# Regrouping of the modulation columns, the start-up order of normalising and transposing x, and the work plan of the first phase

A Trainium2 kernel in Tile, reviewed for correctness before it was run.

## The reference

~~~python
import jax, jax.numpy as jnp
from jax import lax
import numpy as np
D_MODEL = 2048
BATCH = 1
SEQ = 256
DEPTH = 1
N_MIXERS = 2
EXPAND = 2
BRANCH_WIDTH = EXPAND * D_MODEL
SC_WIDTH = 3
LRU_CONV_WIDTH = 4
LRU_HEAD_DIM = 256
LRU_HEADS = BRANCH_WIDTH // LRU_HEAD_DIM
RGLRU_C = 8.0
N_CONV_LAYERS = (DEPTH + 1) // N_MIXERS
N_LRU_LAYERS = DEPTH // N_MIXERS
EPS = 1e-6
kernel_name = "hybrid_shortconv_rglru_adaln"
def rmsnorm(x, g):
    xf = x.astype(jnp.float32)
    y = xf * lax.rsqrt(jnp.mean(xf * xf, axis=-1, keepdims=True) + EPS)
    return (y * g.astype(jnp.float32)).astype(x.dtype)
def adaln(h, c, w, b):
    mod = jnp.einsum('bd,df->bf', jax.nn.silu(c), w) + b
    shift, scale, gate = jnp.split(mod, 3, axis=-1)
    h = h * (1.0 + scale[:, None, :]) + shift[:, None, :]
    return h, gate
def causal_depthwise_conv(u, w):
    width, e = w.shape
    rhs = w[:, None, :].astype(u.dtype)
    return lax.conv_general_dilated(
        u, rhs, window_strides=(1,), padding=[(width - 1, 0)],
        dimension_numbers=('NWC', 'WIO', 'NWC'), feature_group_count=e)
def short_conv_mixer(h, w_in, conv_w, w_out):
    proj = jnp.einsum('bsd,de->bse', h, w_in)
    b_gate, c_gate, v, g = jnp.split(proj, 4, axis=-1)
    u = causal_depthwise_conv(c_gate * v, conv_w)
    y = b_gate * u * jax.nn.silu(g)
    return jnp.einsum('bse,ed->bsd', y, w_out)
def _linear_recurrence_combine(left, right):
    a_l, b_l = left
    a_r, b_r = right
    return a_l * a_r, a_r * b_l + b_r
def rglru_mixer(h, w_in, conv_w, conv_b, w_a, b_a, w_x, b_x, lam, w_out):
    proj = jnp.einsum('bsd,de->bse', h, w_in)
    v, g = jnp.split(proj, 2, axis=-1)
    v = causal_depthwise_conv(v, conv_w) + conv_b
    bsz, seq, e = v.shape
    n_heads, head_dim = w_a.shape[0], w_a.shape[1]
    vh = v.reshape(bsz, seq, n_heads, head_dim)
    r = jax.nn.sigmoid(jnp.einsum('bshi,hij->bshj', vh, w_a) + b_a).reshape(bsz, seq, e)
    i = jax.nn.sigmoid(jnp.einsum('bshi,hij->bshj', vh, w_x) + b_x).reshape(bsz, seq, e)
    log_a = -RGLRU_C * r.astype(jnp.float32) * jax.nn.softplus(-lam.astype(jnp.float32))
    a = jnp.exp(log_a)
    norm_mult = jnp.sqrt(-jnp.expm1(2.0 * log_a))
    b = norm_mult * (i * v).astype(jnp.float32)
    _, hs = lax.associative_scan(_linear_recurrence_combine, (a, b), axis=1)
    y = hs.astype(h.dtype) * jax.nn.silu(g)
    return jnp.einsum('bse,ed->bsd', y, w_out)
def setup_inputs(seed: int = 0) -> dict:
    key = jax.random.key(seed)
    ks = jax.random.split(key, 24)
    D, E, H, Dh = D_MODEL, BRANCH_WIDTH, LRU_HEADS, LRU_HEAD_DIM
    nA, nB = N_CONV_LAYERS, N_LRU_LAYERS
    f32 = jnp.float32
    n = lambda k, shape, s: jax.random.normal(k, shape, f32) * s
    x = jax.random.normal(ks[0], (BATCH, SEQ, D), f32)
    c = jax.random.normal(ks[1], (BATCH, D), f32)
    norm_g = 1.0 + n(ks[2], (DEPTH, D), 0.02)
    ada_w = n(ks[3], (DEPTH, D, 3 * D), 0.5 * D ** -0.5)
    ada_b = n(ks[4], (DEPTH, 3 * D), 0.02)
    sc_w_in = n(ks[5], (nA, D, 4 * E), D ** -0.5)
    sc_conv_w = n(ks[6], (nA, SC_WIDTH, E), SC_WIDTH ** -0.5)
    sc_w_out = n(ks[7], (nA, E, D), E ** -0.5)
    lru_w_in = n(ks[8], (nB, D, 2 * E), D ** -0.5)
    lru_conv_w = n(ks[9], (nB, LRU_CONV_WIDTH, E), LRU_CONV_WIDTH ** -0.5)
    lru_conv_b = n(ks[10], (nB, E), 0.02)
    lru_w_a = n(ks[11], (nB, H, Dh, Dh), Dh ** -0.5)
    lru_b_a = n(ks[12], (nB, H, Dh), 0.02)
    lru_w_x = n(ks[13], (nB, H, Dh, Dh), Dh ** -0.5)
    lru_b_x = n(ks[14], (nB, H, Dh), 0.02)
    a_pow_c = jax.random.uniform(ks[15], (nB, E), f32, minval=0.9, maxval=0.999)
    a0 = a_pow_c ** (1.0 / RGLRU_C)
    lru_lambda = jnp.log(a0) - jnp.log1p(-a0)
    lru_w_out = n(ks[16], (nB, E, D), E ** -0.5)
    final_g = 1.0 + n(ks[17], (D,), 0.02)
    return {
        "x": x, "c": c, "norm_g": norm_g, "ada_w": ada_w, "ada_b": ada_b,
        "sc_w_in": sc_w_in, "sc_conv_w": sc_conv_w, "sc_w_out": sc_w_out,
        "lru_w_in": lru_w_in, "lru_conv_w": lru_conv_w, "lru_conv_b": lru_conv_b,
        "lru_w_a": lru_w_a, "lru_b_a": lru_b_a, "lru_w_x": lru_w_x, "lru_b_x": lru_b_x,
        "lru_lambda": lru_lambda, "lru_w_out": lru_w_out, "final_g": final_g,
    }
def reference(x, c, norm_g, ada_w, ada_b, sc_w_in, sc_conv_w, sc_w_out,
              lru_w_in, lru_conv_w, lru_conv_b, lru_w_a, lru_b_a, lru_w_x, lru_b_x,
              lru_lambda, lru_w_out, final_g):
    for layer in range(DEPTH):
        j = layer // N_MIXERS
        h = rmsnorm(x, norm_g[layer])
        h, gate = adaln(h, c, ada_w[layer], ada_b[layer])
        if layer % N_MIXERS == 0:
            y = short_conv_mixer(h, sc_w_in[j], sc_conv_w[j], sc_w_out[j])
        else:
            y = rglru_mixer(h, lru_w_in[j], lru_conv_w[j], lru_conv_b[j],
                            lru_w_a[j], lru_b_a[j], lru_w_x[j], lru_b_x[j],
                            lru_lambda[j], lru_w_out[j])
        x = x + gate[:, None, :] * y
    return rmsnorm(x, final_g)
_drawn_inputs = setup_inputs
def setup_inputs(seed=0):
    import zlib
    import numpy as np
    out = dict(_drawn_inputs(seed))
    spreads = {}
    factors = {'norm_g': 5.944, 'ada_b': 2.767, 'final_g': 2.829}
    for name, (base, spread) in spreads.items():
        noise = np.random.default_rng([zlib.crc32(name.encode()), seed]).standard_normal(out[name].shape)
        drawn = base * np.exp(spread * noise) if base else spread * noise
        out[name] = __import__('jax').numpy.asarray(drawn.astype(out[name].dtype))
    for name, factor in factors.items():
        out[name] = (out[name] * factor).astype(out[name].dtype)
    return out
~~~

## The kernel before

This version passed the check below.

~~~python
from contextlib import ExitStack, contextmanager
import concourse.bass as bass
import concourse.tile as tile
from concourse import mybir
from concourse._compat import with_exitstack
from concourse.masks import make_identity
F32 = mybir.dt.float32
F32R = mybir.dt.float32r
AF = mybir.ActivationFunctionType
ALU = mybir.AluOpType
P = 128
D = 2048
E = 4096
T = 256
KT = D // P
NCT = E // P
TT = T // P
EPS = 1e-6
CT = 4
NCH = 4
NS = CT * NCH
ADA = [2] * 8
QUARTERS = (1, 2, 3, 0)
SLOT = 2048
ASLOT = 1024
NSLOT = KT // CT + 4 * NCH
LOAD = 0.19
ALOAD = 1.55
PRODUCTS = 0.343
VBLOCK = 0.143
VPIECE = 1.5
VSUM = 1.22
SBLOCK = 0.119
SCOPY = 1.03
SSEED = 2.05
WLAG = 6.0
ALAG = 9.0
WAHEAD = 14.0
AAHEAD = 6.0
def plan():
    steps, ready = [], [0.0] * ADA[0]
    done = {}
    pieces = [(sum(ADA[:g]), nk, i) for g, nk in enumerate(ADA) if g for i in range(4 * nk)]
    load, pe, dve, act = 0.0, 4.0, 0.0, 0.0
    burst = SLOT // P
    def ada():
        nonlocal load, dve
        k0, nk, i = pieces.pop(0)
        steps.append(("ada", k0, nk, i))
        load = max(load, dve - AAHEAD) + ALOAD
        dve = max(dve, load + 2.0) + VPIECE
        if i == 4 * nk - 1:
            ready.extend([dve + ALAG] * nk)
    def products(n, need):
        nonlocal load, pe, dve, act
        load = max(load, pe - WAHEAD)
        pe = max(pe, need, load + min(n, burst) * LOAD + WLAG) + n * PRODUCTS
        load += n * LOAD
        act = max(act, load + 2.0) + n * SBLOCK
        dve = max(dve, load + 2.0) + n * VBLOCK
    def fill():
        while pieces and max(load, dve - AAHEAD) + ALOAD + burst * LOAD + WLAG < pe:
            ada()
    order = [(ch, q) for ch in range(NCH) for q in QUARTERS]
    new = list(order)
    while new or any(k < KT for k in done.values()):
        fill()
        hi = sum(r <= pe for r in ready)
        if new:
            p = new.pop(0)
            done[p] = 0
        else:
            old = [p for p in order if done[p] < KT]
            p = old[0] if hi == KT else min(old, key=lambda p: done[p])
            while hi == done[p]:
                while len(ready) == hi:
                    ada()
                pe = max(pe, ready[hi])
                hi = sum(r <= pe for r in ready)
        products((hi - done[p]) * CT, ready[hi - 1])
        seed = done[p] > 0 and act < dve
        if done[p] == 0:
            act += SCOPY
        elif seed:
            act += SSEED
        else:
            dve += VSUM
        steps.append(("mm", *p, done[p], hi, seed))
        done[p] = hi
    while pieces:
        ada()
    return steps
@with_exitstack
def short_conv_layer(ctx: ExitStack, tc: tile.TileContext, x, c, norm_g, ada_w, ada_b, w_in, conv_w, w_out, final_g, out):
    nc = tc.nc
    PSUM = bass.MemoryType.PSUM
    line = ctx.enter_context(tc.tile_pool(name="line", bufs=1, side="right"))
    line.tile([P, 56], F32, tag="line", name="line")
    const = ctx.enter_context(tc.tile_pool(name="const", bufs=1))
    const.tile([P, 48], F32, tag="line0", name="line0")
    adap = ctx.enter_context(tc.tile_pool(name="adap", bufs=2))
    wpool = ctx.enter_context(tc.tile_pool(name="wpool", bufs=2))
    psum = ctx.enter_context(tc.tile_pool(name="psum", bufs=3, space=PSUM))
    hpool = ctx.enter_context(tc.tile_pool(name="hpool", bufs=1, side="right"))
    line2 = ctx.enter_context(tc.tile_pool(name="line2", bufs=1, side="right"))
    line2.tile([P, 48], F32, tag="line2", name="line2")
    slots = ctx.enter_context(tc.tile_pool(name="slots", bufs=NSLOT, side="right"))
    def slot(shape, name, dtype=F32):
        return slots.tile(shape, dtype, tag="slot", name=name)
    def raw_tile(name):
        return wpool.tile([P, SLOT], F32, tag="raw", name=name, bufs=3)
    after = mybir.DependencyInfo(mybir.DependencyClass.NoSync, mybir.DependencyReason.DATA)
    @contextmanager
    def in_order():
        traced = nc.cur_bb.bb.instructions
        n = len(traced)
        yield
        last = {}
        for ins in list(traced[n:]):
            if ins.engine in last:
                tc.add_manual_dep(ins, last[ins.engine], after, reason="in order")
            last[ins.engine] = ins.name
        ended.update(last)
    @contextmanager
    def behind(last):
        traced = nc.cur_bb.bb.instructions
        n = len(traced)
        yield
        for ins in list(traced[n:]):
            if ins.engine in last:
                tc.add_manual_dep(ins, last[ins.engine], after, reason="behind")
    @contextmanager
    def later(n):
        now = tc.cur_priority
        tc.cur_priority = now + n
        yield
        tc.cur_priority = now
    def first_load(raw, k):
        col = QUARTERS[0] * E
        nc.sync.dma_start(raw[:, k * CT * P : (k + 1) * CT * P], w_in[0, k * P : (k + 1) * P, col : col + CT * P])
    ended = {}
    pinned = ctx.enter_context(ExitStack())
    pinned.enter_context(in_order())
    rows1 = const.tile([80, P], F32, tag="rows1", name="rows1")
    rows2 = const.tile([96, P], F32, tag="rows2", name="rows2")
    HX = D // 2
    GIVE = 300
    LEAD = 80
    IDLE = 6
    ON_PE = (3, 7, 10, 11, 13, 15)
    xt = [[slot([P, HX], f"x{t}{dh}") for dh in range(2)] for t in range(TT)]
    nc.scalar.dma_start(rows1[64:80, :], c.rearrange("o (k p) -> (o k) p", p=P))
    for t in range(TT):
        for dh in range(2):
            nc.sync.dma_start(xt[t][dh], x[t * P : (t + 1) * P, dh * HX : (dh + 1) * HX])
    nc.scalar.dma_start(rows1[0:16, :], norm_g.rearrange("o (k p) -> (o k) p", p=P))
    nc.scalar.dma_start(rows1[16:64, :], ada_b.rearrange("o (k p) -> (o k) p", p=P))
    adas = ada_w[0].rearrange("(k p) (s f) -> p k s f", p=P, s=3)
    NK0 = ADA[0]
    first_ada = []
    for n, (j, kk) in enumerate(((0, 4), (4, 4), (8, 4), (12, 2), (14, 1), (15, 1))):
        at = wpool.tile([P, SLOT], F32, tag=("lo", "hi")[n % 2], name="at0", bufs=3)[:, : kk * 2 * NK0 * P]
        at = at.rearrange("p (k s f) -> p k s f", k=kk, s=2)
        if n == 0:
            wpool.tile([P, 32], F32, tag="line3", name="line3", bufs=1)
        for s in range(2):
            nc.sync.dma_start(at[:, :, s, :], adas[:, j : j + kk, s, 0 : NK0 * P])
        first_ada.extend(at[:, i] for i in range(kk))
    raw0 = raw_tile("raw0")
    for k in range(NK0):
        first_load(raw0, k)
    ident = const.tile([P, P], F32, tag="ident", name="ident")
    make_identity(nc, ident)
    ones = const.tile([P, P], F32, tag="ones", name="ones")
    nc.vector.memset(ones, 1.0)
    eps_t = const.tile([P, 1], F32, tag="eps", name="eps_t")
    nc.vector.memset(eps_t, EPS)
    vec = const.tile([P, 64], F32, tag="vec", name="vec")
    cw = const.tile([P, 96], F32, tag="cw", name="cw")
    silu_c = const.tile([P, KT], F32, tag="silu", name="silu_c")
    def turn(rows, lo, n, dst):
        tp = psum.tile([P, 512], F32, tag="sm", name="tp_v", bufs=2)[:, : n - lo]
        nc.tensor.transpose(tp, rows[lo:n, :], ident[lo:n, lo:n])
        if dst is not None:
            nc.vector.tensor_copy(dst, tp)
        return tp
    def idle(n):
        for _ in range(n):
            nc.tensor.matmul(tp_idle, ident, ones[:, 0:1].to_broadcast([P, 512]), start=True, stop=True)
    warm = const.tile([P, 1], F32, tag="warm", name="warm")
    tp_idle = psum.tile([P, 512], F32, tag="sm", name="tp_idle", bufs=2)
    silu = nc.scalar.activation(silu_c, turn(rows1, 64, 80, None), AF.Silu)
    root = nc.scalar.activation(warm, eps_t, AF.Sqrt)
    tc.add_manual_dep(root.ins, silu.ins.name, after, reason="one change of table")
    tp_v = turn(rows1, 0, 64, None)
    gT = vec[:, 0:KT]
    bias = vec[:, KT : 3 * KT].rearrange("p (s k) -> p s k", s=2)
    idle(IDLE)
    ssq = const.tile([P, 2, TT], F32, tag="ssq", name="ssq")
    rstd = const.tile([P, TT], F32, tag="rstd", name="rstd")
    junk = hpool.tile([P, TT, HX], F32, tag="big", name="junk")
    for t in range(TT):
        for dh in range(2):
            if t == 0:
                sq = nc.scalar.activation(junk[:, t], xt[t][dh], AF.Square, accum_out=ssq[:, dh, t : t + 1])
                tc.add_manual_dep(sq.ins, root.ins.name, after, reason="one change of table")
            else:
                nc.vector.scalar_tensor_tensor(
                    out=junk[:, t], in0=xt[t][dh], scalar=1.0, in1=xt[t][dh], op0=ALU.mult, op1=ALU.mult,
                    accum_out=ssq[:, dh, t : t + 1],
                )
    nc.vector.tensor_copy(vec, tp_v)
    nc.vector.tensor_scalar_add(bias[:, 1], bias[:, 1], 1.0)
    nc.vector.tensor_tensor(out=rstd, in0=ssq[:, 0, :], in1=ssq[:, 1, :], op=ALU.add)
    nc.scalar.activation(rstd, rstd, AF.Sqrt, bias=eps_t, scale=1.0 / D)
    nc.vector.reciprocal(rstd, rstd)
    hT = hpool.tile([P, KT, 2 * T], F32R, tag="big", name="hT")
    hh_ = hT[:, :, 0:T]
    hl_ = hT[:, :, T : 2 * T]
    xs = [slot([P, CT, T], f"xs{j}") for j in range(KT // CT)]
    def turn_x(j):
        tp = psum.tile([P, CT, T], F32, tag="mm", name="tp_x")
        for i in range(CT):
            for t in range(TT):
                c0 = (j * CT + i) % 8 * P
                nc.tensor.transpose(tp[:, i, t * P : (t + 1) * P], xt[t][j // 2][:, c0 : c0 + P], ident)
        return tp
    def keep_x(j, tp):
        for i in range(CT):
            k = j * CT + i
            nc.scalar.activation(xs[j][:, i], tp[:, i], AF.Copy, scale=gT[:, k : k + 1])
    mod = const.tile([P, 2, KT], F32, tag="mod", name="mod")
    def modulate(k0, nk, sums):
        ks = slice(k0, k0 + nk)
        sums = sums.rearrange("p (s k) -> p s k", s=2)
        nc.vector.tensor_tensor(out=mod[:, :, ks], in0=sums, in1=bias[:, :, ks], op=ALU.add)
        for k in range(k0, k0 + nk):
            hf = xs[k // CT][:, k % CT, :]
            nc.scalar.activation(hh_[:, k], hf, AF.Identity, bias=mod[:, 0, k : k + 1], scale=mod[:, 1, k : k + 1])
            nc.vector.tensor_scalar(
                out=hf, in0=hf, scalar1=mod[:, 1, k : k + 1], scalar2=mod[:, 0, k : k + 1], op0=ALU.mult, op1=ALU.add
            )
            nc.vector.tensor_tensor(out=hl_[:, k], in0=hf, in1=hh_[:, k].bitcast(F32), op=ALU.subtract)
    def hi_tile():
        return wpool.tile([P, SLOT], F32R, tag="hi", name="hi", bufs=3)
    def lo_tile(lo_tag="lo"):
        return wpool.tile([P, SLOT], F32R, tag=lo_tag, name="lo", bufs=3)
    def split_hi(raw, n, hi=None):
        hi = hi_tile() if hi is None else hi
        nc.scalar.copy(hi[:, :n], raw[:, :n])
        return hi
    def split_lo(raw, n, hi, lo_tag="lo", lo=None):
        lo = lo_tile(lo_tag) if lo is None else lo
        nc.vector.tensor_tensor(out=lo[:, :n], in0=raw[:, :n], in1=hi[:, :n].bitcast(F32), op=ALU.subtract)
        return hi, lo
    HALF = SLOT // 2
    other_half = [None]
    def places(n):
        if n <= HALF and other_half[0]:
            tiles, other_half[0] = other_half[0], None
            return [b[:, HALF:SLOT] for b in tiles]
        tiles = raw_tile("raw_s"), hi_tile(), lo_tile()
        other_half[0] = tiles if n <= HALF else None
        return tiles
    def split(raw, n, lo_tag="lo"):
        return split_lo(raw, n, split_hi(raw, n), lo_tag)
    sums0 = psum.tile([P, 512], F32, tag="sm", name="sum0", bufs=2)
    gv0 = adap.tile([P, 2, 2 * P], F32, tag="gv", name="gv0")[:, :, 0 : NK0 * P]
    for dh in range(2):
        for t in range(TT):
            nc.scalar.activation(xt[t][dh], xt[t][dh], AF.Copy, scale=rstd[:, t : t + 1])
    for j in range(2):
        keep_x(j, turn_x(j))
    def sum0(k, rows, col, halves=(0, 1)):
        for o in range(2 * NK0):
            if o // NK0 in halves:
                nc.tensor.matmul(
                    sums0[:, o * P : (o + 1) * P], rows[:, o // NK0, (o % NK0) * P : (o % NK0 + 1) * P],
                    col.to_broadcast([P, P]),
                    start=k == ON_PE[0] and o == 0, stop=k is None, skip_group_check=True,
                )
    for k in range(KT):
        c_k = silu_c[:, k : k + 1]
        at, gv = first_ada[k], gv0
        if k in ON_PE:
            if k == 10:
                keep_x(2, turn_x(2))
            sum0(k, at, c_k, (0,) if k == KT - 1 else (0, 1))
            if k < KT - 1:
                continue
            at, gv = at[:, 1], gv0[:, 1]
        if k == 0:
            nc.vector.tensor_scalar_mul(gv, at, c_k)
        else:
            nc.vector.scalar_tensor_tensor(out=gv, in0=at, scalar=c_k, in1=gv, op0=ALU.mult, op1=ALU.add)
    for half in range(2):
        sum0(None, gv0, ones[:, 0:1], (half,))
    pieces0 = [split(raw0[:, 0 : CT * P], CT * P)]
    hi0 = [split_hi(raw0[:, k * CT * P : (k + 1) * CT * P], CT * P) for k in range(1, NK0)]
    modulate(0, NK0, sums0.rearrange("p (o f) -> p o f", o=2 * NK0)[:, :, 0])
    tp_3 = turn_x(3)
    pinned.close()
    with behind(ended):
        keep_x(3, tp_3)
        for k in range(1, NK0):
            pieces0.append(split_lo(raw0[:, k * CT * P : (k + 1) * CT * P], CT * P, hi0[k - 1]))
    def conv(ct, u, cv):
        nc.scalar.activation(u, cv, AF.Copy, scale=cw[:, 64 + ct : 65 + ct])
        nc.vector.scalar_tensor_tensor(
            out=u[:, 1:T], in0=cv[:, 0 : T - 1], scalar=cw[:, 32 + ct : 33 + ct], in1=u[:, 1:T], op0=ALU.mult, op1=ALU.add
        )
        nc.vector.scalar_tensor_tensor(
            out=u[:, 2:T], in0=cv[:, 0 : T - 2], scalar=cw[:, ct : ct + 1], in1=u[:, 2:T], op0=ALU.mult, op1=ALU.add
        )
    def split_y(dst, y):
        nc.scalar.copy(dst[:, :, 0, :], y)
        nc.vector.tensor_tensor(out=dst[:, :, 1, :], in0=y, in1=dst[:, :, 0, :].bitcast(F32), op=ALU.subtract)
    acc = {}
    sums = {}
    def ada_piece(k0, nk, piece):
        w = nk * P
        kk = ASLOT // (2 * w)
        if piece == 0:
            sums[k0] = adap.tile([P, 2, 2 * P], F32, tag="gv", name="gv")
        gv = sums[k0][:, :, 0:w]
        j = piece * kk
        at = adap.tile([P, ASLOT], F32, tag="at", name="at", bufs=4)
        at4 = at.rearrange("p (k s f) -> p k s f", k=kk, s=2)
        for s in range(2):
            nc.sync.dma_start(at4[:, :, s, :], adas[:, j : j + kk, s, k0 * P : k0 * P + w])
        with later(GIVE):
            ada_sums(j, kk, at4, gv)
        if j + kk == KT:
            with later(-LEAD):
                ada_done(k0, nk, gv)
    def ada_sums(j, kk, at4, gv):
        for i in range(kk):
            c_k = silu_c[:, j + i : j + i + 1]
            if j + i == 0:
                with behind(ended):
                    nc.vector.tensor_scalar_mul(gv, at4[:, i], c_k)
            else:
                nc.vector.scalar_tensor_tensor(out=gv, in0=at4[:, i], scalar=c_k, in1=gv, op0=ALU.mult, op1=ALU.add)
    def ada_done(k0, nk, gv):
        tp = psum.tile([P, 4, P], F32, tag="sm", name="tp_g", bufs=2)
        gs = const.tile([P, 4], F32, tag="gs", name="gs", bufs=2)
        for o in range(2 * nk):
            nc.tensor.transpose(tp[:, o, :], gv[:, o // nk, (o % nk) * P : (o % nk + 1) * P], ident)
        nc.vector.reduce_sum(gs[:, 0 : 2 * nk], tp[:, 0 : 2 * nk, :], axis=mybir.AxisListType.X)
        modulate(k0, nk, gs[:, 0 : 2 * nk])
    opener = [None]
    def product(dst, hi, lo, k, i, begins, left, ends):
        w, h = ((hi, hh_), (hi, hl_), (lo, hh_))[i]
        mm = last_mm[0] = nc.tensor.matmul(dst, w, h[:, k], start=begins and left, stop=ends, skip_group_check=True)
        if begins and left:
            opener[0] = mm
        elif begins:
            tc.add_manual_dep(mm.ins, opener[0].ins.name, after, reason="the bank's flags are cleared first")
    def chunk_products(bank, hi, lo, o0, k, k0, k1, seed=False, late=False):
        begins = k == k0 and not seed
        terms = [(m, i) for i in (0, 2, 1) for m in range(CT)] if late else [(m, i) for m in range(CT) for i in range(3)]
        for m, i in terms:
            o = slice(o0 + m * P, o0 + (m + 1) * P)
            product(bank[:, m, :], hi[:, o], lo[:, o], k, i, begins and i == 0, m % 2 == 0, k == k1 - 1 and (m, i) == terms[-1])
    last_mm = [None]
    def keep(ch, q, k0, bank, seed=False):
        if k0 == 0 or seed:
            if k0 == 0:
                acc[ch, q] = slot([P, CT, T], f"acc{ch}{q}")
            nc.scalar.copy(acc[ch, q], bank)
        else:
            nc.vector.tensor_tensor(out=acc[ch, q], in0=bank, in1=acc[ch, q], op=ALU.add)
    def part(ch, q, k0, k1, seed):
        col = q * E + ch * CT * P
        step = SLOT // (CT * P)
        first = k0
        bank = psum.tile([P, CT, T], F32, tag="mm", name="mm_s")
        if seed:
            nc.scalar.copy(bank, acc[ch, q])
        if pieces0:
            for k in range(NK0):
                chunk_products(bank, *pieces0[k], 0, k, k0, k1, late=True)
            pieces0.clear()
            k0 = NK0
        for s0 in range(k0, k1, step):
            sk = min(step, k1 - s0)
            n = sk * CT * P
            raw, hi, lo = places(n)
            nc.sync.dma_start(
                raw[:, :n].rearrange("p (k f) -> p k f", k=sk),
                w_in[0, s0 * P : (s0 + sk) * P, col : col + CT * P].rearrange("(k p) f -> p k f", p=P),
            )
            with behind(ended if len(acc) < 3 else {}):
                split_lo(raw, n, split_hi(raw, n, hi), lo=lo)
            for i in range(sk):
                chunk_products(bank, hi, lo, i * CT * P, s0 + i, k0, k1, seed)
        keep(ch, q, first, bank, seed)
    ys = []
    def mixed(ch):
        for h in range(0, CT, 2):
            cq, vq, gq, bq = (acc[ch, q][:, h : h + 2, :] for q in QUARTERS)
            nc.vector.tensor_tensor(out=cq, in0=cq, in1=vq, op=ALU.mult)
            nc.scalar.activation(gq, gq, AF.Silu)
            for j in range(2):
                conv(ch * CT + h + j, vq[:, j, :], cq[:, j, :])
            nc.vector.tensor_tensor(out=gq, in0=gq, in1=bq, op=ALU.mult)
            nc.vector.tensor_tensor(out=vq, in0=vq, in1=gq, op=ALU.mult)
            ys.append(slot([P, 2, 2, T], f"y{len(ys)}", F32R))
            split_y(ys[-1], vq)
    LATER = (10, 14)
    whole = [0] * NCH
    for kind, *step in plan():
        if kind == "ada":
            ada_piece(*step)
        else:
            ch, k1 = step[0], step[3]
            part(*step)
            if step[2] == 0 and len(acc) in LATER:
                with tc.issue_after(last_mm[0].ins), behind(ended):
                    if len(acc) == LATER[0]:
                        nc.sync.dma_start(rows2[:, :], conv_w.rearrange("w (k p) -> (w k) p", p=P))
                    else:
                        turn(rows2, 0, 96, cw)
            whole[ch] += k1 == KT
            if k1 == KT and whole[ch] == 4:
                mixed(ch)
    ys.extend(slot([P, 2, 2, T], f"y{j}", F32R) for j in range(len(ys), NCT // 2))
    gates = [slot([P, 2, 512], f"gate{j}") for j in range(2)]
    zs = [slot([P, 2, 2, T], f"z{j}") for j in range(2)]
    for j in range(2):
        nc.sync.dma_start(
            gates[j].rearrange("p a f -> p (a f)"),
            ada_b[0:1, 2 * D + j * 1024 : 2 * D + (j + 1) * 1024].partition_broadcast(P),
        )
    def gate(dc):
        return gates[dc // 2][:, dc % 2, :]
    gate_todo = [(dc, j) for dc in range(4) for j in range(0, KT, 2)]
    gacc = [None]
    def gate_piece():
        if not gate_todo:
            return
        dc, j = gate_todo.pop(0)
        at = adap.tile([P, ASLOT], F32, tag="at", name="at_g", bufs=4)
        at3 = at.rearrange("p (k f) -> p k f", k=2)
        with later(GIVE):
            gate_sums(dc, j, at3)
    def gate_sums(dc, j, at3):
        nc.sync.dma_start(at3, adas[:, j : j + 2, 2, dc * 512 : (dc + 1) * 512])
        if j == 0:
            gacc[0] = adap.tile([P, 512], F32, tag="gv", name="gacc")
        ga = gacc[0]
        for i in range(2):
            s = silu_c[:, j + i : j + i + 1]
            if j + i == 0:
                nc.vector.tensor_scalar_mul(ga, at3[:, i, :], s)
            else:
                nc.vector.scalar_tensor_tensor(out=ga, in0=at3[:, i, :], scalar=s, in1=ga, op0=ALU.mult, op1=ALU.add)
        if j + 2 == KT:
            ps = psum.tile([P, 512], F32, tag="sm", name="ps_gate", bufs=2)
            nc.tensor.matmul(ps, ones, ga, start=True, stop=True)
            nc.vector.tensor_tensor(out=gate(dc), in0=ps, in1=gate(dc), op=ALU.add)
    KP = 8
    n_piece = 0
    for ct in range(NS, NCT, 2):
        for q in QUARTERS:
            bank = psum.tile([P, CT, T], F32, tag="mm", name="mm_b")[:, 0:2]
            col = q * E + ct * P
            for kp in range(0, KT, KP):
                raw = raw_tile("raw")
                nc.sync.dma_start(
                    raw.rearrange("p (k f) -> p k f", k=KP),
                    w_in[0, kp * P : (kp + KP) * P, col : col + 2 * P].rearrange("(k p) f -> p k f", p=P),
                )
                hi, lo = split(raw, SLOT)
                for m in range(2):
                    for i in range(KP):
                        k = kp + i
                        o = slice((i * 2 + m) * P, (i * 2 + m + 1) * P)
                        for j in range(3):
                            product(bank[:, m, :], hi[:, o], lo[:, o], k, j, k == 0 and j == 0, m == 0, k == KT - 1 and j == 2)
                n_piece += 1
                if n_piece % 2 == 0:
                    gate_piece()
            z = zs[q // 2][:, q % 2]
            if q == 1:
                nc.scalar.copy(z, bank)
                zc = z
            elif q == 2:
                nc.vector.tensor_tensor(out=zc, in0=bank, in1=zc, op=ALU.mult)
                for j in range(2):
                    conv(ct + j, z[:, j, :], zc[:, j, :])
                u = z
            elif q == 3:
                nc.scalar.activation(z, bank, AF.Silu)
                nc.vector.tensor_tensor(out=u, in0=u, in1=z, op=ALU.mult)
            else:
                nc.vector.tensor_tensor(out=u, in0=bank, in1=u, op=ALU.mult)
                split_y(ys[ct // 2], u)
    while gate_todo:
        gate_piece()
    big = hpool.tile([P, 4, D], F32, tag="big", name="big")
    fg = big[:, 2, :]
    for t in range(TT):
        nc.sync.dma_start(big[:, t, :], x[t * P : (t + 1) * P, :])
    nc.sync.dma_start(fg, final_g.rearrange("(o d) -> o d", o=1).partition_broadcast(P))
    fsq = const.tile([P, TT, 4], F32, tag="fsq", name="fsq")
    EP = 4
    LATE = 3
    def out_mm(po, t, ep, hi, lo):
        for i in range(EP):
            ct = ep * EP + i
            y = ys[ct // 2][:, ct % 2]
            yh = y[:, 0, t * P : (t + 1) * P]
            yl = y[:, 1, t * P : (t + 1) * P]
            o = slice(i * 512, (i + 1) * 512)
            opens = ct == 0 and dc < 3
            nc.tensor.matmul(po, yh, hi[:, o], start=opens, stop=False, skip_group_check=True)
            nc.tensor.matmul(po, yh, lo[:, o], start=False, stop=False, skip_group_check=True)
            nc.tensor.matmul(po, yl, hi[:, o], start=False, stop=ct == NCT - 1, skip_group_check=True)
    part_sum = const.tile([P, TT], F32, tag="part_sum", name="part_sum")
    def finish(t):
        fs = const.tile([P, 1], F32, tag="fs", name="fs", bufs=2)
        nc.scalar.activation(fs, fsq[:, t, 3:4], AF.Sqrt, bias=part_sum[:, t : t + 1])
        nc.vector.reciprocal(fs, fs)
        for c0, n, vector in ((0, 512, True), (512, 512, False), (1536, 512, True), (1024, 512, False)):
            dd = slice(c0, c0 + n)
            r = big[:, t, dd]
            if c0 == 1536:
                nc.vector.scalar_tensor_tensor(out=r, in0=po[t], scalar=fs, in1=fg[:, dd], op0=ALU.mult, op1=ALU.mult)
            elif vector:
                nc.vector.tensor_scalar_mul(r, r, fs)
            else:
                nc.scalar.activation(r, r, AF.Copy, scale=fs)
            nc.sync.dma_start(out[t * P : (t + 1) * P, dd], r)
    for dc in range(4):
        dcs = slice(dc * 512, (dc + 1) * 512)
        both = [psum.tile([P, TT, 512], F32, tag="mm", name="mm_o") for _ in range(1 + (dc == 3))]
        po = [both[-t][:, t] for t in range(TT)]
        n_ep = NCT // EP
        late = []
        if dc == 3:
            for t in range(TT):
                nc.scalar.copy(po[t], big[:, t, dcs])
        for ep in range(n_ep):
            first = dc == 0 and ep == 0
            raw = wpool.tile([P, SLOT], F32, tag="raw" if first else "lo", name="raw_o", bufs=3)
            nc.sync.dma_start(
                raw.rearrange("p (k f) -> p k f", k=EP),
                w_out[0, ep * EP * P : (ep + 1) * EP * P, dcs].rearrange("(k p) f -> p k f", p=P),
            )
            if dc == 3:
                raw3 = raw.rearrange("p (k f) -> p k f", k=EP)
                nc.vector.tensor_tensor(
                    out=raw3, in0=raw3, in1=gate(dc).unsqueeze(1).to_broadcast([P, EP, 512]), op=ALU.mult
                )
            hi, lo = split(raw, SLOT, "raw")
            out_mm(po[0], 0, ep, hi, lo)
            if dc == 3 and ep >= n_ep - LATE:
                late.append((ep, hi, lo))
            else:
                out_mm(po[1], 1, ep, hi, lo)
        def gated(t, bank, c0, n):
            cs = slice(dc * 512 + c0, dc * 512 + c0 + n)
            r = big[:, t, cs]
            p0 = (dc % 2) * 1024 + t * 512 + c0
            pr = big[:, 3, p0 : p0 + n]
            if dc == 3:
                nc.scalar.activation(pr, bank, AF.Square, scale=D**-0.5, accum_out=fsq[:, t, dc : dc + 1])
                return
            nc.vector.tensor_tensor(out=pr, in0=bank, in1=gate(dc)[:, c0 : c0 + n], op=ALU.mult)
            nc.vector.tensor_tensor(out=r, in0=r, in1=pr, op=ALU.add)
            nc.scalar.activation(pr, r, AF.Square, scale=D**-0.5, accum_out=fsq[:, t, dc : dc + 1])
            nc.vector.tensor_tensor(out=r, in0=r, in1=fg[:, cs], op=ALU.mult)
            if dc == 2:
                ps = part_sum[:, t : t + 1]
                nc.vector.reduce_sum(ps, fsq[:, t, 0:3], axis=mybir.AxisListType.X)
                nc.vector.tensor_scalar_add(ps, ps, EPS)
        gated(0, po[0], 0, 512)
        if dc == 3:
            finish(0)
        for ep, hi, lo in late:
            out_mm(po[1], 1, ep, hi, lo)
        gated(1, po[1], 0, 512)
    finish(1)
_INS = ["x", "c", "norm_g", "ada_w", "ada_b", "sc_w_in", "sc_conv_w", "sc_w_out", "final_g"]
def kernel(**inputs):
    import numpy as _np
    import concourse.bacc as _bacc
    from concourse.bass_utils import run_bass_kernel_spmd as _run
    nc = _bacc.Bacc("TRN2", target_bir_lowering=False, num_devices=1)
    arrays, args = {}, []
    for name in _INS:
        a = _np.ascontiguousarray(inputs[name])
        if name in ("x", "sc_conv_w"):
            a = a.reshape(a.shape[1:])
        arrays[f"in_{name}_dram"] = a
        args.append(nc.dram_tensor(f"in_{name}_dram", a.shape, mybir.dt.from_np(a.dtype), kind="ExternalInput").ap())
    args.append(nc.dram_tensor("out_0_dram", (T, D), F32, kind="ExternalOutput").ap())
    with tile.TileContext(nc, schedule_with_timeline_sim=True) as tc:
        short_conv_layer(tc, *args)
    r = _run(nc, [arrays], core_ids=[0])
    return r.results[0]["out_0_dram"].reshape(1, T, D)
~~~

## The change

The change lets the first projection products start sooner. The first modulation group shrinks from two 128-column blocks to one, so only half of the shift and scale weights must arrive and be reduced before the first product. The second group is also one block, and its four pieces are forced in early through `EARLY`. The row scaling of x is shared between VectorE and ScalarE, and the transposes `turn_x(2)` and `turn_x(3)`, which the first product does not need, move behind the pinned start-up sequence.

~~~diff
--- before.py
+++ after.py
@@ -18,9 +18,10 @@
 EPS = 1e-6
 CT = 4
 NCH = 4
 NS = CT * NCH
-ADA = [2] * 8
+ADA = [1, 1] + [2] * 7
+EARLY = (0, 1, 1, 1, 1)
 QUARTERS = (1, 2, 3, 0)
 SLOT = 2048
 ASLOT = 1024
 NSLOT = KT // CT + 4 * NCH
@@ -62,10 +63,13 @@
         while pieces and max(load, dve - AAHEAD) + ALOAD + burst * LOAD + WLAG < pe:
             ada()
     order = [(ch, q) for ch in range(NCH) for q in QUARTERS]
     new = list(order)
+    early = list(EARLY)
     while new or any(k < KT for k in done.values()):
         fill()
+        for _ in range(early.pop(0) if early else 0):
+            ada()
         hi = sum(r <= pe for r in ready)
         if new:
             p = new.pop(0)
             done[p] = 0
@@ -145,9 +149,9 @@
     rows2 = const.tile([96, P], F32, tag="rows2", name="rows2")
     HX = D // 2
     GIVE = 300
     LEAD = 80
-    IDLE = 6
+    IDLE = 4
     ON_PE = (3, 7, 10, 11, 13, 15)
     xt = [[slot([P, HX], f"x{t}{dh}") for dh in range(2)] for t in range(TT)]
     nc.scalar.dma_start(rows1[64:80, :], c.rearrange("o (k p) -> (o k) p", p=P))
     for t in range(TT):
@@ -265,13 +269,13 @@
     def split(raw, n, lo_tag="lo"):
         return split_lo(raw, n, split_hi(raw, n), lo_tag)
     sums0 = psum.tile([P, 512], F32, tag="sm", name="sum0", bufs=2)
     gv0 = adap.tile([P, 2, 2 * P], F32, tag="gv", name="gv0")[:, :, 0 : NK0 * P]
-    for dh in range(2):
-        for t in range(TT):
-            nc.scalar.activation(xt[t][dh], xt[t][dh], AF.Copy, scale=rstd[:, t : t + 1])
-    for j in range(2):
-        keep_x(j, turn_x(j))
+    for t in range(TT):
+        nc.vector.tensor_scalar_mul(xt[t][0], xt[t][0], rstd[:, t : t + 1])
+        nc.scalar.activation(xt[t][1], xt[t][1], AF.Copy, scale=rstd[:, t : t + 1])
+    keep_x(0, turn_x(0))
+    tp_1 = turn_x(1)
     def sum0(k, rows, col, halves=(0, 1)):
         for o in range(2 * NK0):
             if o // NK0 in halves:
                 nc.tensor.matmul(
@@ -282,10 +286,8 @@
     for k in range(KT):
         c_k = silu_c[:, k : k + 1]
         at, gv = first_ada[k], gv0
         if k in ON_PE:
-            if k == 10:
-                keep_x(2, turn_x(2))
             sum0(k, at, c_k, (0,) if k == KT - 1 else (0, 1))
             if k < KT - 1:
                 continue
             at, gv = at[:, 1], gv0[:, 1]
@@ -296,13 +298,14 @@
     for half in range(2):
         sum0(None, gv0, ones[:, 0:1], (half,))
     pieces0 = [split(raw0[:, 0 : CT * P], CT * P)]
     hi0 = [split_hi(raw0[:, k * CT * P : (k + 1) * CT * P], CT * P) for k in range(1, NK0)]
-    modulate(0, NK0, sums0.rearrange("p (o f) -> p o f", o=2 * NK0)[:, :, 0])
-    tp_3 = turn_x(3)
+    modulate(0, NK0, sums0[:, : 2 * NK0 * P].rearrange("p (o f) -> p o f", f=P)[:, :, 0])
+    keep_x(1, tp_1)
     pinned.close()
     with behind(ended):
-        keep_x(3, tp_3)
+        for j in range(2, KT // CT):
+            keep_x(j, turn_x(j))
         for k in range(1, NK0):
             pieces0.append(split_lo(raw0[:, k * CT * P : (k + 1) * CT * P], CT * P, hi0[k - 1]))
     def conv(ct, u, cv):
         nc.scalar.activation(u, cv, AF.Copy, scale=cw[:, 64 + ct : 65 + ct])
~~~

## The check

The check is the build for the chip, then a run in the instruction-level simulator with its race detector on. The run must end, and the outputs must be finite and agree with the reference within bounds. The ways it can end:

A. it passes
B. a data race: two accesses to the same memory (SBUF, PSUM or DRAM) that nothing orders, a PSUM bank conflict among them
C. a semaphore race: a wait that different increments can meet, or an increment or clear that is not ordered with a wait and can change what the wait sees
D. deadlock or hang: instructions wait on each other for ever, whether the build finds the cycle, the simulator stops, or the run times out
E. NaN or inf turns up in an output or on the way
F. wrong values: finite, but they differ from the reference by more than the check allows
G. a read of memory that was never written or still holds another tile's data, or an access out of bounds
H. the build refuses the kernel: no space, an operand or instruction that the hardware rules do not allow, or a check of the builder such as low-precision accumulation
I. the chip stops the program with an error

## The review, before the run

**Group sizes.** `ADA = [1, 1] + [2] * 7` sums to 16 = KT.
- A one-block group has w = 128 and `kk = ASLOT // (2 * w)` = 4. The plan gives it `4 * nk` = 4 pieces, which covers 16 k. A two-block group has 8 pieces of 2.
- `EARLY` pops four of the 60 pieces, so the list cannot run empty there.

**First sum.** With NK0 = 1, `sums0` uses 256 columns.
- The single `start` falls at k = 3, o = 0 and clears the bank's bits. The first write of o = 1 then overwrites.
- k = 15 sends half 0 to TensorE and half 1 to VectorE, as before.
- The old split by `o=2 * NK0` would have given 256-wide groups. The new `sums0[:, : 2 * NK0 * P]` with `f=P` gives [P, 2] at step 128. `modulate` turns that into [P, 2, 1], matching `bias[:, :, ks]` and `mod[:, :, ks]`.

**First part.** `pieces0` holds one entry and `hi0` is empty. The plan's first step has hi = 1, so after `k0 = NK0` the range(1, 1) is empty. No second `start` can wipe the bank.

**x path.**
- `turn_x(0)` and `turn_x(1)` read `xt[t][0]`, now scaled on VectorE. `turn_x(2)` and `turn_x(3)` read `xt[t][1]`, scaled on ScalarE.
- The squares read x before either scaling: `rstd` depends on them, and Tile tracks the tiles.
- `modulate(0, 1)` needs only `xs[0]`, filled by `keep_x(0)` earlier in the trace. Blocks 4 and up need `keep_x(1)` and later, also traced before their `ada_done`.

**PSUM slots.** "mm" is 3 × 2 banks and "sm" is 2 × 1, filling all eight.
- The four `tp_x` tiles take three slots. The fourth waits for `keep_x(0)`, which is pinned and depends on nothing later. The first product bank waits for another `keep_x`. There is no cycle.
- In "sm", `turn(rows2…)` at the fourteenth accumulator precedes the transpose for k0 = 2. By the plan's arithmetic that part covers only k = 0 and 1, so it does not wait for that transpose.

**wpool at start-up.** Six `at0` tiles fill the three "hi" and three "lo" slots. Every reader of them comes before `split(raw0…)` in the trace, so the pinned order can proceed.

**Shared halves in `places`: the least trusted place.** A half-used raw/hi/lo set keeps its slots until a later small piece uses the other half.
- Working the plan through gives eight 512-column pieces, then seven of 1024, nine of 512 and eleven of 1024. That is 35, an odd count.
- The last, for (2,3) at k 2–4, leaves a half open across five full pieces: (2,0), (3,1), (3,2), (3,3) and (3,0). Then (0,1) at k 4–6 takes the second half.
- Those five can turn over in the two remaining slots of each tag. None depends on the open half, and the open half is not a new first write. Throughput suffers; nothing waits in a circle.
- Both halves are written for exactly n columns before reading, so no stale bytes are read.

**Odd block counts.** sk = 1 gives [P, 1, 512] on both DMA sides. By that working all parts reach k = 2 before k = 4 is ready; sk = 3 would still fit as a full tile.

**Seeds.** Per the Trainium skill's PSUM page, an engine write leaves the accumulate bits alone, so seeding needs bits already set. The first seeded part follows sixteen opening parts that write every column of their two banks on all partitions, so the recycled slots have them set.

**SBUF slots.** 20 slots hold 4 x, 4 xs and 12 accumulators. Later accumulators take the x slots once the transposes end.

**Accumulators in adap.** "gv" has two buffers: `gv0`, then k0 = 1. The k0 = 2 tile waits only for the last `sum0`, which is pinned earlier. "at" has four, each freed by its own sums.

**Numerics.** Scaling is fp32 on either engine. More partial sums only change rounding slightly. `IDLE` only changes dummy matmuls.

A 0.85, B 0.02, C 0.01, D 0.05, E 0.01, F 0.03, G 0.01, H 0.02, I 0.00
Forecast: A.

## The result

The version passed the check. It also gave the right result on a Trainium2 chip.

## An earlier try

An earlier version of this change read memory that it had not written, or went out of bounds:

~~~text
RuntimeError: Attempt to read data for psum tensor sum0_158 (id: 4) accessed memory that's partially uninitialized
~~~

From that version to this one:

~~~diff
--- before.py
+++ after.py
@@ -299,7 +299,7 @@
         sum0(None, gv0, ones[:, 0:1], (half,))
     pieces0 = [split(raw0[:, 0 : CT * P], CT * P)]
     hi0 = [split_hi(raw0[:, k * CT * P : (k + 1) * CT * P], CT * P) for k in range(1, NK0)]
-    modulate(0, NK0, sums0.rearrange("p (o f) -> p o f", o=2 * NK0)[:, :, 0])
+    modulate(0, NK0, sums0[:, : 2 * NK0 * P].rearrange("p (o f) -> p o f", f=P)[:, :, 0])
     keep_x(1, tp_1)
     pinned.close()
     with behind(ended):
~~~

## Which parts matter

Each of these was run through the same check:

- the change without its part at lines 66 to 68 (from `while new or any(k < KT for k in done.values()):`) of the kernel before: passed the check
- the change without its part at lines 149 to 149 (from `IDLE = 6`) of the kernel before: passed the check

## Why

The version passes because every size derived from `NK0` follows the smaller first group, and because the reordered start-up work still meets its consumers through tracked tiles.

**The view of the first sums.** This was the dangerous place, and the earlier try decides it.
- `sum0` writes `sums0[:, o * P : (o + 1) * P]` for o in `range(2 * NK0)`. With `NK0` = 2 that is four groups of 128, all 512 columns. With `NK0` = 1 it is columns 0 to 255.
- The old view, `rearrange("p (o f) -> p o f", o=2 * NK0)`, divides the whole 512-column tile. With `NK0` = 2 the groups are 128 wide, so index 0 of each is column 0, 128, 256 or 384.
- With `NK0` = 1 the groups are 256 wide and the view reads columns 0 and 256. No instruction writes column 256 of `sums0`. The simulator stopped on "accessed memory that's partially uninitialized", naming `sum0_158`.
- The diff between the tries alters that line alone. `sums0[:, : 2 * NK0 * P]` with `f=P` reads columns 0 and 128, both written.

**Accumulation in that bank.** The single `start` is at k = 3, o = 0. The Trainium skill's PSUM page says it clears the bits of the whole bank, so the first write of o = 1 overwrites and later ones add. For k = 15, half 0 goes to TensorE and half 1 into `gv0[:, 1]`. `sum0(None, ...)` then adds both halves. No term is lost or counted twice.

**First product part.** `pieces0` now has one entry and `hi0` none. `part` sets `k0 = NK0`, and the plan's first part ends at k1 = 1, so the load loop is empty.

**Transposes of x.**
- `turn_x(0)` and `turn_x(1)` read `xt[t][0]`, now scaled on VectorE. `turn_x(2)` and `turn_x(3)` read `xt[t][1]`, scaled on ScalarE. Tile orders each read after its in-place write.
- Of the `xs` tiles, `modulate(0, NK0, ...)` reads `xs[0]` alone, filled by `keep_x(0)` earlier in the code. `keep_x` for the rest stands before any `ada_done` that reads it.
- In code order the "mm" tiles are four `tp_x`, then the first product bank, over three slots. The fourth `tp_x` waits on `keep_x(0)` and the bank on `keep_x(1)`. Both holders stand earlier in code, so there is no cycle.

**The plan.** `ADA` sums to 16. A one-block group is four pieces of kk = 4, in agreement with `4 * nk`. The run without lines 66 to 68 passed, so correctness does not rest on forcing the second group early. Working the plan's arithmetic gives nine opening parts at k1 = 1 and the next at k1 = 2, which fits the eight 512-column pieces counted in the review.

**Dummy matmuls.** The run with the `IDLE` part left out passed, so six of them pass the check as well as four.

**Not settled.** The moved transposes, the engine swap for the scaling and the new `ADA` were not run separately. Their safety is argued from the code, as is the safety of a half-used set in `places`. No timing is shown, so whether the change is faster is not known.

## On a chip

The run on a Trainium2 chip gave the right result, so for this version the simulator pass was borne out. A chip would not be expected to stop the earlier try's read: the Trainium skill's PSUM page says that a start matmul clears bits and not data, and that unwritten bytes keep old data that VectorE can read. That the earlier try would give wrong numbers there is an inference, not run.

## The review in hindsight

The forecast of A was right. The step that decided it was the first-sum paragraph: it counted that `sums0` uses 256 columns, saw that "The old split by `o=2 * NK0` would have given 256-wide groups", and checked that the new view steps by 128. That is the line on which the earlier try failed.

The review did not say what the old view would have done, which is to read column 256, never written. It named `places` as its least trusted part, and nothing went wrong there in the runs shown; the earlier try broke at the view, which the review had checked and rightly found sound in this version. The counts of 512-column and 1024-column pieces were worked out before concluding; a recount of the first ten parts agrees with its eight pieces of 512 before the first of 1024.

## What to carry to other kernels

When a group count shrinks, check every view that divides a whole tile by that count. The tile keeps its size, so the stride grows and the view can reach columns that nothing writes. Slice to the written width first and fix the inner size. The simulator reported such a read as uninitialised PSUM, but on a chip unwritten bytes simply keep old data, so it may give no error.
